# A change to a kernel

A Trainium2 kernel in Tile. Each change is traced through the code before it is run; then its result is given, and at the end why.

## The inputs

From the reference program:

~~~python
D_MODEL = 1024
BATCH = 1
SEQ = 128
DEPTH = 4
DEC_BATCH = 1
DEC_SEQ = 256
PAST_LEN = 128
GRID_W = 64
N_MIXERS = 3
N_LRU_LAYERS = (DEPTH + 2) // 3
N_SC_LAYERS = (DEPTH + 1) // 3
N_POOL_LAYERS = DEPTH // 3
D_RNN = D_MODEL
N_LRU_BLOCKS = 16
LRU_BLOCK = D_RNN // N_LRU_BLOCKS
LRU_CONV_W = 4
LRU_PAD_L = 2
LRU_PAD_R = 1
LRU_C = 8.0
SC_CONV_W = 3
POOL_WINDOWS = (2, 4, 8, 16)
N_POOL_GROUPS = 4
POOL_GROUP = D_MODEL // N_POOL_GROUPS
D_FF = 4 * D_MODEL
ALPHA = (2.0 * DEPTH) ** 0.25
BETA = (8.0 * DEPTH) ** -0.25
LN_EPS = 1e-5
kernel_name = 'hybrid_rglru_shortconv_pool_diffusion_step'
_drawn_inputs = setup_inputs
def setup_inputs(seed: int = 0) -> dict:
    key = jax.random.key(seed)
    ks = jax.random.split(key, 32)
    f32 = jnp.float32
    def nrm(k, shape, s):
        return jax.random.normal(k, shape, f32) * s
    u = jax.random.uniform(ks[20], (N_LRU_LAYERS, 2, D_RNN), f32, minval=0.9, maxval=0.999)
    sig = u ** (1.0 / LRU_C)
    lam = jnp.log(sig) - jnp.log1p(-sig)
    return {
        'x_prompt': nrm(ks[0], (BATCH, SEQ, D_MODEL), 1.0),
        'x_sample': nrm(ks[1], (DEC_BATCH, DEC_SEQ, D_MODEL), 1.0),
        'state_lru': nrm(ks[2], (DEC_BATCH, N_LRU_LAYERS, 2, D_RNN), 0.5),
        'c': nrm(ks[3], (DEC_BATCH, D_MODEL), 1.0),
        'c_ctx': nrm(ks[4], (D_MODEL,), 1.0),
        'w_mod': nrm(ks[5], (DEPTH, D_MODEL, 6 * D_MODEL), D_MODEL ** -0.5),
        'b_mod': nrm(ks[6], (DEPTH, 6 * D_MODEL), 0.02),
        'ln_g': 1.0 + nrm(ks[7], (DEPTH, 2, D_MODEL), 0.02),
        'ln_b': nrm(ks[8], (DEPTH, 2, D_MODEL), 0.02),
        'mlp_w1': nrm(ks[9], (DEPTH, D_MODEL, D_FF), D_MODEL ** -0.5),
        'mlp_b1': nrm(ks[10], (DEPTH, D_FF), 0.02),
        'mlp_w2': nrm(ks[11], (DEPTH, D_FF, D_MODEL), BETA * D_FF ** -0.5),
        'mlp_b2': nrm(ks[12], (DEPTH, D_MODEL), 0.02),
        'lru_w_in': nrm(ks[13], (N_LRU_LAYERS, D_MODEL, 2 * D_RNN), D_MODEL ** -0.5),
        'lru_conv_w': nrm(ks[14], (N_LRU_LAYERS, LRU_CONV_W, D_RNN), LRU_CONV_W ** -0.5),
        'lru_conv_b': nrm(ks[15], (N_LRU_LAYERS, D_RNN), 0.02),
        'lru_w_a': nrm(ks[16], (N_LRU_LAYERS, 2, N_LRU_BLOCKS, LRU_BLOCK, LRU_BLOCK), LRU_BLOCK ** -0.5),
        'lru_b_a': nrm(ks[17], (N_LRU_LAYERS, 2, D_RNN), 0.02),
        'lru_w_x': nrm(ks[18], (N_LRU_LAYERS, 2, N_LRU_BLOCKS, LRU_BLOCK, LRU_BLOCK), LRU_BLOCK ** -0.5),
        'lru_b_x': nrm(ks[19], (N_LRU_LAYERS, 2, D_RNN), 0.02),
        'lru_lambda': lam,
        'lru_w_out': nrm(ks[21], (N_LRU_LAYERS, D_RNN, D_MODEL), BETA * D_RNN ** -0.5),
        'sc_w_in': nrm(ks[22], (N_SC_LAYERS, D_MODEL, 3 * D_MODEL), D_MODEL ** -0.5),
        'sc_conv_w': nrm(ks[23], (N_SC_LAYERS, SC_CONV_W, D_MODEL), SC_CONV_W ** -0.5),
        'sc_w_out': nrm(ks[24], (N_SC_LAYERS, D_MODEL, D_MODEL), BETA * D_MODEL ** -0.5),
        'pool_w': nrm(ks[25], (N_POOL_LAYERS, N_POOL_GROUPS, POOL_GROUP, POOL_GROUP), BETA * POOL_GROUP ** -0.5),
        'pool_scale': 1.0 + nrm(ks[26], (N_POOL_LAYERS, D_MODEL), 0.1),
    }
def setup_inputs(seed=0):
    import zlib
    import numpy as np
    out = dict(_drawn_inputs(seed))
    spreads = {}
    factors = {'mlp_b1': 4.834, 'mlp_b2': 3.475, 'lru_b_a': 8.0, 'lru_b_x': 8.0, 'pool_scale': 3.84}
    for name, (base, spread) in spreads.items():
        noise = np.random.default_rng([zlib.crc32(name.encode()), seed]).standard_normal(out[name].shape)
        drawn = base * np.exp(spread * noise) if base else spread * noise
        out[name] = __import__('jax').numpy.asarray(drawn.astype(out[name].dtype))
    for name, factor in factors.items():
        out[name] = (out[name] * factor).astype(out[name].dtype)
    return out
~~~

## The kernel

This version passes the check below. Parts that the changes do not touch are left out, as marked.

~~~python
import heapq
import math
from contextlib import ExitStack
import numpy as np
import concourse.bass as bass
import concourse.tile as tile
from concourse import mybir
from concourse._compat import with_exitstack
F32 = mybir.dt.float32
F32R = mybir.dt.float32r
I32 = mybir.dt.int32
AF = mybir.ActivationFunctionType
ALU = mybir.AluOpType
P = 128
D = 1024
C = D // P
DEPTH = 4
TP = 128
TS = 256
T = TP + TS
DFF = 4 * D
ALPHA = (2.0 * DEPTH) ** 0.25
LN_EPS = 1e-5
GRID_W = 64
WINDOWS = (2, 4, 8, 16)
CONDS = ((0, TP), (TP, T))
LG = 388
LB = 392
LRU_SEG = ((0, TP, 0), (TP + 3, TP + 3 + TS, TP))
HG = 392
SCB = T + 3
PG = T + 8
PBUF = T + 24
BLK = 16
def ktouter(ms, kts):
    return [(k, m) for k in kts for m in ms]
def mouter(ms, kts):
    return [(k, m) for m in ms for k in kts]
K8 = list(range(8))
ORD_W1A = ktouter(range(4), K8) + mouter(range(4, 16), K8)
ORD_W1B = mouter(range(16, 32), K8)
ORD_W2 = [mouter(range(8), range(16 * h, 16 * h + 16)) for h in range(2)]
ORD_LIN = ktouter([8, 9, 0, 1], K8) + mouter([10, 11, 2, 3, 12, 13, 4, 5, 14, 15, 6, 7], K8)
_early, _late = range(6), (6, 7)
ORD_LOUT = (
    mouter(range(5), _early)
    + mouter([0], _late)
    + mouter([5], _early)
    + mouter([1, 2], _late)
    + mouter([6], _early)
    + mouter([3, 4, 5, 6], _late)
    + mouter([7], K8)
)
SC_M = [m for c in range(8) for m in (8 + c, 16 + c, c)]
ORD_SCIN = ktouter(SC_M[:4], K8) + mouter(SC_M[4:], K8)
ORD_OUT = mouter(range(8), K8)
ORD_POOL = [(2 * g + k, 2 * g + m) for g in range(4) for m in range(2) for k in range(2)]
SH1, SC1, G1, SH2, SC2, G2 = range(6)
ORD_MOD_PE = [
# ... lines 60 to 67 left out
ORD_MOD_DVE = [[(l, s) for s in (SH1, SC1, SC2)] for l in (1, 2, 3)]
MOD_PE = {v: i for i, v in enumerate(ORD_MOD_PE)}
MOD_DVE = {v: i for i, v in enumerate(sum(ORD_MOD_DVE, []))}
PCOLS = {}
# ... lines 72 to 94 left out
NPAR = _n
NEARLY = PCOLS["pos"][1]
NSCR = 12 * LB
RAW_BUFS = 4
W_BUFS = 4
@with_exitstack
def backbone_kernel(ctx, tc, xT, par, wmod0, wmodp, wmodv, w1, w2, lin, lgate, lout, scin, scout, poolw, y_out, st_out):
    nc = tc.nc
    act, vec, gp, pe = nc.scalar, nc.vector, nc.gpsimd, nc.tensor
    const = ctx.enter_context(tc.tile_pool(name="const", bufs=1))
    rawp = ctx.enter_context(tc.tile_pool(name="rawp", bufs=RAW_BUFS))
    wp = ctx.enter_context(tc.tile_pool(name="wp", bufs=W_BUFS))
    hidp = ctx.enter_context(tc.tile_pool(name="hidp", bufs=16))
    hp = ctx.enter_context(tc.tile_pool(name="hp", bufs=1))
    scr = ctx.enter_context(tc.tile_pool(name="scr", bufs=1))
    tmpp = ctx.enter_context(tc.tile_pool(name="tmpp", bufs=9))
    psp = ctx.enter_context(tc.tile_pool(name="psp", bufs=8, space=bass.MemoryType.PSUM))
    uid = [0]
    def nm(s):
        uid[0] += 1
        return f"{s}_{uid[0]}"
    def acc():
        return psp.tile([P, 512], F32, tag="acc", name=nm("acc"))
    def tmp(n=T):
        return tmpp.tile([P, LB], F32, tag="tmp", name=nm("tmp"))[:, :n]
    def cst(n, name, dt=F32):
        return const.tile([P, n], dt, tag=name, name=name)
    items = []
    def X(fn):
        items.append(("x", fn))
    def G(ap, fn):
        items.append(("g", ap, fn))
    def W(ap, tiles):
        raw = ["raw", ap, (len(tiles) + 7) // 8]
        for i in range(0, len(tiles), 8):
            items.append(("w", raw, i // 8, tiles[i : i + 8]))
    def SPLIT(*ks):
        items.append(("s", ks))
    tickno = [0]
    heap = []
    seq = [0]
    def defer(n, fn):
        seq[0] += 1
        heapq.heappush(heap, (tickno[0] + n, seq[0], fn))
    def tick():
        tickno[0] += 1
        while heap and heap[0][0] <= tickno[0]:
            heapq.heappop(heap)[2]()
    def flush():
        while heap:
            heapq.heappop(heap)[2]()
    def mm3(ps, hi, lo, xs, first, last, lazy=None):
        xhi, xlo = xs
        pe.matmul(ps, lhsT=hi, rhs=xhi, start=first, stop=False)
        pe.matmul(ps, lhsT=lo, rhs=xhi, start=False, stop=False)
        late = lambda: pe.matmul(ps, lhsT=hi, rhs=xlo, start=False, stop=last)
        if lazy is None:
            late()
        else:
            lazy.append(late)
    def linear(blocks, order, rhs, done, kt, wide=0, before=None):
        open_ = {}
        lazy, fin = [], []
        def make(i, k, m):
            def f(hi, lo):
                if before:
                    before(i)
                if m not in open_:
                    open_[m] = [acc(), 0]
                ps, cnt = open_[m]
                x = rhs(k, m)
                mm3(ps[:, : x[0].shape[-1]], hi, lo, x, cnt == 0, cnt == kt - 1, lazy if i < wide else None)
                open_[m][1] += 1
                if cnt == kt - 1:
                    del open_[m]
                    fin.append((m, ps))
                if i >= wide or i % 4 == 3:
                    for g in lazy:
                        g()
                    lazy.clear()
                    for a in fin:
                        done(*a)
                    fin.clear()
            return f
        for i in range(0, len(order), BLK):
            W(blocks[i // BLK], [make(i + t, k, m) for t, (k, m) in enumerate(order[i : i + BLK])])
    def split_hi_lo(src, hi, lo, on_lo=None):
        act.activation(hi, src, AF.Copy)
        (on_lo or vec).tensor_tensor(lo, src, hi.bitcast(F32), op=ALU.subtract)
    par_e = cst(NEARLY, "par_e")
    par_t = cst(NPAR, "par")
    def pv(name):
        a, b = PCOLS[name]
        return par_t[:, a:b]
    ones_s = cst(P, "ones_s")
    ones_m = cst(P, "ones_m")
    sil = const.tile([P, C, 32], F32, tag="sil", name="sil")
# ... lines 192 to 203 left out
    pick = cst(64, "pick")
    Xt = [cst(T, f"X{c}") for c in range(C)]
    modT = {}
    comb = {}
    def lnv(t, l, j):
        o = (l * 2 + j) * C * 2
        return t[:, o : o + C * 2]
    def col(t, c, k):
        i = 2 * c + k
        return t[:, i : i + 1]
    def lru_col(t, j, c, d):
        i = (j * C + c) * 2 + d
        return t[:, i : i + 1]
# ... lines 217 to 221 left out
        vec.tensor_scalar(sth, sth, 1.0, 0.5, op0=ALU.add, op1=ALU.mult)
# ... lines 223 to 244 left out
        vec.tensor_tensor(y, y, lam, op=ALU.max)
        vec.tensor_scalar(y, y, 85.0, -1.0, op0=ALU.min, op1=ALU.mult)
        vec.tensor_scalar(n, y, 1.4426950408889634, mag, op0=ALU.mult, op1=ALU.add)
# ... lines 248 to 253 left out
        vec.tensor_scalar(e.bitcast(I32), n.bitcast(I32), 23, None, op0=ALU.logical_shift_left)
        stt(e, q, 1.0, e, op0=ALU.add, op1=ALU.mult)
        vec.tensor_scalar(q, e, 2.0, None, op0=ALU.add)
        vec.reciprocal(q, q)
        vec.tensor_tensor(r, e, q, op=ALU.mult)
        vec.tensor_tensor(s2, r, r, op=ALU.mult)
# ... lines 260 to 266 left out
        vec.tensor_scalar(c8q, y, 2.0, None, op0=ALU.mult)
# ... lines 268 to 270 left out
    def gemv(l, v):
        src = wmodp[MOD_PE[l, v]]
        def chunk(k):
            def f(raw):
                if k == 0:
                    gps[0] = acc()
                for i in range(2):
                    for j in range(4):
                        pe.matmul(
                            gps[0][32 * j : 32 * j + 32, :256],
                            lhsT=sil[:, 2 * k + i, :],
                            rhs=raw[:, 1024 * i + 256 * j : 1024 * i + 256 * j + 256],
                            start=(k == 0 and i == 0),
                            stop=(k == 3 and i == 1),
                            tile_position=(0, 32 * j),
                        )
                if k == 3:
                    ps = gps[0]
                    def end():
                        collect(l, v, ps[:, :256], 0)
                        finish(l, v)
                    if in_tail[0]:
                        done_later.append(end)
                    else:
                        end()
            return f
        return [(src[k], chunk(k)) for k in range(4)]
    def collect(l, v, ps, c0):
        if (l, v) not in modT:
            modT[l, v] = const.tile([P, 2 * C], F32, tag=f"m{l % 2}{v}", name=f"m{l}{v}")
# ... lines 301 to 312 left out
    def finish(l, v):
        m = modT[l, v]
        n2 = 2 * C
        def ct(s):
            return const.tile([P, n2], F32, tag=f"{s}{l % 2}", name=f"{s}{l}")
# ... lines 318 to 344 left out
    def mac(vecs, first, step):
        t = scr.tile([P, NSCR], F32, tag="scr", name=nm("mac"))
        raw = [t[:, :2048], scr.tile([P, 6 * LB], F32, tag="xs", name=nm("macr"))]
        sums = [[t[:, 2048 + 1024 * i + 512 * k : 2560 + 1024 * i + 512 * k] for k in range(2)] for i in range(2)]
        blocks = [(v, h, b) for v in vecs for h in range(2) for b in range(2)]
        def fetch(i):
            if i < len(blocks):
                v, h, b = blocks[i]
                nc.sync.dma_start(raw[i % 2][:, :2048], wmodv[MOD_DVE[v], h, b])
        def one(i, q, k):
            a = sums[i // 2 % 2][k]
            x = raw[i % 2][:, 512 * q : 512 * q + 512]
            c = 4 * (i % 2) + q
            w = sil[:, c, k : k + 1]
            if c == 0:
                vec.tensor_scalar(a, x, w, None, op0=ALU.mult)
            else:
                vec.scalar_tensor_tensor(a, x, w, a, op0=ALU.mult, op1=ALU.add)
        def close(i):
            (l, v), h, _ = blocks[i]
            ps = acc()
            for k in range(2):
# ... lines 367 to 379 left out
        fetch(1)
        at = lambda n: first + int(n * step)
        for i in range(len(blocks)):
            for q in range(4):
                for k in range(2):
                    defer(at(8 * i + 2 * q + k), lambda a=(i, q, k): one(*a))
            defer(at(8 * i + 8) + 2, lambda i=i: fetch(i + 2))
            if i % 2 == 1:
                defer(at(8 * i + 8) + 10, lambda i=i: close(i))
    first_mod = const.tile([P, 32], F32, tag="m00", name="m00")
    first_ps = [None]
    def gemv_first(h):
        def chunk(k):
            def f(raw):
                if k == 0:
                    first_ps[0] = acc()
                for i in range(2):
                    for j in range(4):
                        pe.matmul(
                            first_ps[0][32 * j : 32 * j + 32, :256],
                            lhsT=sil[:, 2 * k + i, :],
                            rhs=raw[:, 1024 * i + 256 * j : 1024 * i + 256 * j + 256],
                            start=(k == 0 and i == 0),
                            stop=(k == 3 and i == 1),
                            tile_position=(0, 32 * j),
                        )
                if k == 3:
                    t = tmp(256)
                    vec.transpose(t, first_ps[0][:, :256])
                    sel = lambda x: x.rearrange("p (s c k) -> p s c k", s=2, k=2)[:, :, 4 * h : 4 * h + 4, :]
                    o = PCOLS["bmod0"][0]
                    vec.tensor_tensor(
                        sel(first_mod),
                        t.rearrange("p (s c k) -> p s c k", s=2, k=32)[:, :, :, 0:2],
                        sel(par_e[:, o : o + 32]),
                        op=ALU.add,
                    )
                    one = first_mod[:, 16 + 8 * h : 24 + 8 * h]
                    vec.tensor_scalar(one, one, 1.0, None, op0=ALU.add)
            return f
        return [(wmod0[h, k], chunk(k)) for k in range(4)]
    gq = [q for v in ORD_MOD_PE for q in gemv(*v)]
    gpos = [0]
    def GV(n):
        for _ in range(n):
            if gpos[0] < len(gq):
                G(*gq[gpos[0]])
                gpos[0] += 1
    def parking(back):
        fetch, use = park()
        items.insert(len(items) - back, ("x", fetch))
        return use
    def spread(start, n):
        n = min(n, len(gq) - gpos[0])
        body = items[start:]
        del items[start:]
        at = [(i + 1) * len(body) // (n + 1) for i in range(n)]
        for i, it in enumerate(body):
            while at and at[0] <= i:
                at.pop(0)
                GV(1)
            items.append(it)
        GV(len(at))
    hcur = {"first": []}
    def resid(c, ps, g, segs=((0, TP, 0), (TP, T, TP))):
        for k, (a, b, o) in enumerate(segs):
            n = b - a
            vec.scalar_tensor_tensor(
                Xt[c][:, o : o + n], ps[:, a:b], col(g, c, k), Xt[c][:, o : o + n], op0=ALU.mult, op1=ALU.add
            )
    def ln_evac(idx, segs=((0, TP, 0), (TP, T, TP)), fast=False, late=False):
        sq = {}
        held = []
        s2eng = vec if fast else gp
        def done(c, ps):
            resid(c, ps, comb["g", idx], segs)
            if c == 0:
                defer(1 if late else 3, shift)
            elif 0 in sq:
                stat(c)
            else:
                held.append(c)
        def shift():
            pss = acc()
            pe.matmul(pss[:, :T], lhsT=ones_s, rhs=Xt[0], start=True, stop=True)
            act.activation(ssb, pss[:, :T], AF.Copy)
            for i in range(2 if late else C):
                (vec if fast and i > 2 else gp).tensor_tensor(Xt[i], Xt[i], ssb, op=ALU.subtract)
            if late:
                hcur["late"] = True
                hcur["m"] = acc(), acc()
            sq[0] = True
            stat(0)
            for i in held:
                stat(i)
            held.clear()
        def stat(c):
            sq[c] = tmp()
            act.activation(sq[c], Xt[c], AF.Square)
            if late:
                for m, x in zip(hcur["m"], (Xt[c], sq[c])):
                    pe.matmul(m[:, :T], lhsT=ones_m, rhs=x, start=(c == 0), stop=(c == C - 1))
            elif c == 1:
                gp.tensor_tensor(s1t, Xt[0], Xt[1], op=ALU.add)
                s2eng.tensor_tensor(s2t, sq[0], sq[1], op=ALU.add)
            elif 1 < c < 7:
                gp.tensor_tensor(s1t, s1t, Xt[c], op=ALU.add)
                s2eng.tensor_tensor(s2t, s2t, sq[c], op=ALU.add)
            elif c == 7:
                hcur["sq7"] = sq[7]
            if c == 4:
                act.activation(warm, Xt[4][:, 0:1], AF.Abs_reciprocal_sqrt)
        return done
    def ln_tail(idx, dst, parked=None, ng=3, lazy=False):
        def stats_a():
            in_tail[0] = True
            if hcur.pop("late", None):
                return
            m1, m2 = acc(), acc()
            hcur["m"] = (m1, m2)
            pe.matmul(m1[:, :T], lhsT=ones_m, rhs=s1t, start=True, stop=False)
            pe.matmul(m2[:, :T], lhsT=ones_m, rhs=s2t, start=True, stop=False)
            pe.matmul(m1[:, :T], lhsT=ones_m, rhs=Xt[7], start=False, stop=True)
            pe.matmul(m2[:, :T], lhsT=ones_m, rhs=hcur["sq7"], start=False, stop=True)
        X(stats_a)
        if parked:
            X(parked)
        GV(ng)
        def tail():
            m1, m2 = (t[:, :T] for t in hcur["m"])
            msq, v, y0, w, r = tmp(), tmp(), tmp(), tmp(), tmp()
            def cen(c):
                vec.tensor_tensor(Xt[c], Xt[c], m1, op=ALU.subtract)
            act.activation(msq, m1, AF.Square)
            vec.scalar_tensor_tensor(v, m2, LN_EPS, msq, op0=ALU.add, op1=ALU.subtract)
            act.activation(y0, v, AF.Abs_reciprocal_sqrt)
            cen(0)
            vec.tensor_tensor(w, v, y0, op=ALU.mult)
            vec.scalar_tensor_tensor(w, w, -0.5, y0, op0=ALU.mult, op1=ALU.mult)
            done_r = vec.scalar_tensor_tensor(r, w, 1.5, y0, op0=ALU.add, op1=ALU.mult)
            hold = [None]
            def chunk(c):
                vec.tensor_tensor(Xt[c], Xt[c], r, op=ALU.mult)
                nxt = dst(c)
                if c + 2 < C:
                    cen(c + 2)
                if hold[0]:
                    hold[0]()
                hold[0] = nxt
                if c == C - 1 or (lazy and c % 2 == 1):
                    nxt()
                    hold[0] = None
            hcur["chunk"] = chunk
            hcur["first"] = []
            with tc.issue_after(done_r.ins):
                cen(1)
                if not lazy:
                    chunk(0)
                    with ExitStack() as es:
                        for ins in hcur["first"]:
                            es.enter_context(tc.issue_after(ins.ins))
                        chunk(1)
                    for c in range(2, C):
                        chunk(c)
                for f in done_later:
                    f()
                done_later.clear()
                in_tail[0] = False
        X(tail)
    def mod_h(c, src, gg, bb, out, offs=((0, TP), (TP, T)), on_vec=False):
        for k, (a, b) in enumerate(CONDS):
            o = offs[k][0]
            if on_vec:
                last = vec.tensor_scalar(
                    out[:, o : o + b - a], src[:, a:b], col(gg, c, k), col(bb, c, k), op0=ALU.mult, op1=ALU.add
                )
                hcur["first"] = [last]
            else:
                act.activation(
                    out[:, o : o + b - a], src[:, a:b], AF.Identity, bias=col(bb, c, k), scale=col(gg, c, k)
                )
    def h_pair(c, n):
        if c == 0:
            hcur["t"] = hp.tile([P, C * 2 * LB], F32R, tag="h", name=nm("h"))
        t = hcur["t"][:, c * 2 * LB : (c + 1) * 2 * LB]
        hcur[c] = (t[:, :n], t[:, LB : LB + n])
        return hcur[c]
    def new_h(c, h, n=T, lo_eng=None):
        hi, lo = h_pair(c, n)
        ins = act.activation(hi, h, AF.Copy)
        if c == 0:
            hcur["first"].append(ins)
        return lambda: (lo_eng or vec).tensor_tensor(lo, h, hi.bitcast(F32), op=ALU.subtract)
    def park(n=3):
        todo = gq[gpos[0] : gpos[0] + n]
        gpos[0] += len(todo)
        def fetch():
            if not todo:
                return
            t = hp.tile([P, C * 2 * LB], F32, tag="h", name=nm("park"))
            for i, q in enumerate(todo):
                v = t[:, i * BLK * P : (i + 1) * BLK * P]
                nc.sync.dma_start(v, q[0])
                parked.append((q[1], v))
        def use():
            for f, v in parked:
                f(v)
            parked.clear()
        parked = []
        return fetch, use
    def pad(t):
        for a, b in ((0, 2), (2 + TP, 5 + TP), (5 + T, HG)):
            gp.memset(t[:, a:b], 0.0)
        return (2, 0), (5 + TP, 0)
    def to_h(idx, kind):
        def dst(c):
            gg, bb = comb["h", idx]
            if kind == "pool":
                mod_h(c, Xt[c], gg, bb, pool_buf[c], offs=((8, 0), (16 + TP, 0)))
                fin = pool_stage(c)
            else:
                h = tmp(HG if kind == "lru" else T)
                mod_h(c, Xt[c], gg, bb, h, offs=pad(h) if kind == "lru" else CONDS, on_vec=(c == 0))
                fin = new_h(c, h, h.shape[-1])
            l, j = divmod(idx - 1, 2)
            g = lnv(ag, l, j)
            if j == 0:
                def update():
                    xb = comb["xb", idx]
                    for k, (a, b) in enumerate(CONDS):
                        gp.tensor_scalar(
                            Xt[c][:, a:b], Xt[c][:, a:b], col(g, c, k), col(xb, c, k), op0=ALU.mult, op1=ALU.add
                        )
                defer(16 + 6 * c, update)
            else:
                xb = lnv(ab, l, j)
                gp.tensor_scalar(Xt[c], Xt[c], col(g, c, 0), col(xb, c, 0), op0=ALU.mult, op1=ALU.add)
            if hcur.get("late"):
                gp.tensor_tensor(Xt[c], Xt[c], ssb, op=ALU.subtract)
            return fin
        return dst
    def final_y(c):
        g, b = lnv(pv("lng"), DEPTH - 1, 1), lnv(pv("lnb"), DEPTH - 1, 1)
        ins = act.activation(Xt[c], Xt[c], AF.Identity, bias=col(b, c, 0), scale=col(g, c, 0))
        if c == 0:
            hcur["first"] = [ins]
        nc.sync.dma_start(y_out[c], Xt[c])
        return lambda: None
    hrhs = lambda k, m: hcur[k]
    hid = {}
    def hslot(m, n=T):
        t = hidp.tile([P, 2 * LB], F32R, tag="hid", name=nm("hid"))
        hid[m] = (t[:, :n], t[:, n : 2 * n])
        return hid[m]
    def hraw():
        return hidp.tile([P, 2 * LB], F32, tag="hid", name=nm("hidf"))
    hidrhs = lambda k, m: hid[k % 16]
    def mlp(l, todo=()):
        if todo:
            X(lambda: mac(todo, 32, 4.4))
        def up(m, ps):
            i = PCOLS["b1"][0] + l * 32 + m
            r, q = tmp(), tmp()
            hi, lo = hslot(m % 16)
            act.activation(r, ps[:, :T], AF.Relu, bias=par_t[:, i : i + 1])
            act.activation(hi, r, AF.Square)
            vec.tensor_tensor(q, r, r, op=ALU.mult)
            vec.tensor_tensor(lo, q, hi.bitcast(F32), op=ALU.subtract)
        def down0(m, ps):
            resid(m, ps, comb["g", 2 * l + 1])
        linear([w1[l, i] for i in range(8)], ORD_W1A, hrhs, up, 8, wide=32)
        linear([w2[l, i] for i in range(8)], ORD_W2[0], hidrhs, down0, 16)
        linear([w1[l, 8 + i] for i in range(8)], ORD_W1B, hrhs, up, 8)
        linear([w2[l, 8 + i] for i in range(8)], ORD_W2[1], hidrhs, ln_evac(2 * l + 1), 16)
        return parking(12)
    def lru(l, j, ng):
        S = {}
        ring = [0]
        def alloc():
            S["y"] = [hslot(c, LG) for c in range(C)]
            t = scr.tile([P, NSCR], F32, tag="scr", name=nm("lru"))
            xs = scr.tile([P, 6 * LB], F32R, tag="xs", name=nm("xs"))
            at = [0]
            def take(n):
                at[0] += n
                return t[:, at[0] - n : at[0]]
            S["xst"] = [xs[:, 2 * LB * i : 2 * LB * (i + 1)] for i in range(3)]
            S["xct"] = [take(LB) for _ in range(4)]
            S["ring"] = [hraw() for _ in range(8)] + [take(2 * LB) for _ in range(2)]
            S["ggt"] = [take(LB) for _ in range(4)]
        def buf():
            ring[0] += 1
            return S["ring"][ring[0] % len(S["ring"])][:, : 2 * LG]
        def rec_done(c, ps):
            xc = S["xct"][c % 4][:, :LG]
# ... lines 675 to 677 left out
            def conv():
                vec.tensor_scalar(
                    xc, ps[:, 0:LG], par_t[:, w : w + 1], par_t[:, cb : cb + 1], op0=ALU.mult, op1=ALU.add
                )
                for k in range(1, 4):
                    vec.scalar_tensor_tensor(
                        xc, ps[:, k : k + LG], par_t[:, w + k : w + k + 1], xc, op0=ALU.mult, op1=ALU.add
                    )
            t = S["xst"][c % 3]
            S["xs", c] = (t[:, :LG], t[:, LG : 2 * LG])
            d = 4 if c == 1 else 0
            defer(1 + d, conv)
            defer(4 + d, lambda: act.activation(t[:, :LG], xc, AF.Copy))
            defer(
                4 + d,
                lambda: vec.tensor_tensor(t[:, LG : 2 * LG], xc, t[:, :LG].bitcast(F32), op=ALU.subtract),
            )
        def gates(g):
            def make(i):
                c, d, k = 2 * g + i // 4, (i // 2) % 2, i % 2
                def f(hi, lo):
                    if i % 4 == 0:
                        S["tr", c], S["ti", c] = buf(), buf()
                    ps = acc()[:, :LG]
                    mm3(ps, hi, lo, S["xs", c], True, True)
                    dst = S[("tr", "ti")[k], c][:, d * LG : (d + 1) * LG]
                    act.activation(dst, ps, AF.Tanh, scale=0.5, bias=lru_col((bah, bxh)[k], j, c, d))
                    if i == 7:
                        chain(g)
                return f
            W(lgate[j, g], [make(i) for i in range(8)])
# ... lines 709 to 712 left out
            def s_p(c):
                ti = S["ti", c]
                vec.scalar_tensor_tensor(
                    two(ti),
                    two(ti),
                    1.0,
                    S["xc", c].unsqueeze(1).to_broadcast([P, 2, LG]),
                    op0=ALU.add,
                    op1=ALU.mult,
                )
            def s_tau(c):
                S["tau", c] = buf()
                for d in range(2):
                    s = slice(d * LG, (d + 1) * LG)
                    cq = lru_col(c8q, j, c, d)
                    act.activation(S["tau", c][:, s], S["tr", c][:, s], AF.Tanh, scale=cq, bias=cq)
            def s_sqrt(c):
                act.activation(S["tau", c], S["tau", c], AF.Sqrt, scale=0.25)
                gp.tensor_tensor(S["ti", c], S["ti", c], S["tau", c], op=ALU.mult)
            def s_a(c):
                S["a", c] = buf()
                for d in range(2):
                    s = slice(d * LG, (d + 1) * LG)
                    ch = lru_col(c8h, j, c, d)
                    act.activation(S["a", c][:, s], S["tr", c][:, s], AF.Exp, scale=ch, bias=ch)
            def s_u(c):
                a, u = S["a", c], S["ti", c]
                vec.scalar_tensor_tensor(u, a, 1.0, u, op0=ALU.add, op1=ALU.mult)
                e = PCOLS["edge"][0] + (j * C + c) * 6
                gp.memset(gap(a), 0.0)
                gp.tensor_copy(gap(u), two(par_t[:, e : e + 6]))
            def s_scan(c):
                a, u, h = S["a", c], S["ti", c], S["tr", c]
                n = LG - 1
                vec.tensor_tensor_scan(h[:, :n], a[:, :n], u[:, :n], 0.0, op0=ALU.mult, op1=ALU.add)
                hb = PCOLS["h0b"][0] + j * C + c
                rev = lambda t: t[:, LG : LG + n][:, ::-1]
                vec.tensor_tensor_scan(rev(h), rev(a), rev(u), par_t[:, hb : hb + 1], op0=ALU.mult, op1=ALU.add)
            def s_sum(c):
                h = S["tr", c]
                hs = tmp(LG)
                gp.memset(hs[:, LG - 1 :], 0.0)
                gp.tensor_tensor(hs[:, : LG - 1], h[:, : LG - 1], h[:, LG : 2 * LG - 1], op=ALU.add)
                i = j * 16 + c
                gp.tensor_copy(st[:, i : i + 1], h[:, TP - 1 : TP])
                gp.tensor_copy(st[:, i + 8 : i + 9], h[:, LG : LG + 1])
                S["hs", c] = hs
            def s_y(c):
                gg = S["gg", c]
                vec.scalar_tensor_tensor(gg, gg, 0.5, S["hs", c], op0=ALU.mult, op1=ALU.mult)
                hi, lo = S["y"][c]
                split_hi_lo(gg, hi, lo)
# ... lines 765 to 776 left out
        def gate_done(c, ps):
            ps = ps[:, :LG]
            q, t = tmp(LG), tmp(LG)
            gg = S["ggt"][c % 4][:, :LG]
            S["gg", c] = gg
            k0 = 0.7978845608028654
            act.activation(q, ps, AF.Square, scale=math.sqrt(k0 * 0.044715))
            def poly():
                vec.scalar_tensor_tensor(q, q, k0, ps, op0=ALU.add, op1=ALU.mult)
            defer(1, poly)
            defer(3, lambda: act.activation(t, q, AF.Tanh))
            defer(4, lambda: vec.scalar_tensor_tensor(gg, t, 1.0, ps, op0=ALU.add, op1=ALU.mult))
        def in_done(m, ps):
            (rec_done if m >= 8 else gate_done)(m % 8, ps)
        def cut(n):
            out = part[: n]
            del part[:n]
            items.extend(out)
        def lrhs(k, m):
            hi, lo = hcur[k]
            return (hi, lo) if m >= 8 else (hi[:, 2 : 2 + LG], lo[:, 2 : 2 + LG])
        X(alloc)
        start = len(items)
        linear([lin[j, i] for i in range(8)], ORD_LIN, lrhs, in_done, 8, wide=32)
        part = items[start:]
        del items[start:]
        cut(5)
        gates(0)
        cut(3)
        gates(1)
        cut(4)
        gates(2)
        cut(3)
        gates(3)
        cut(1)
        spread(start + 4, ng)
        linear([lout[j, i] for i in range(4)], ORD_LOUT, lambda k, m: S["y"][k], ln_evac(2 * l, segs=LRU_SEG, fast=True), 8)
        return parking(6)
    def short_conv(l, ng=0):
        start = len(items)
        S = {}
        def alloc():
            S["y"] = [hslot(c) for c in range(C)]
            S["buf"] = [hraw() for _ in range(2)]
            S["cv"] = [hraw() for _ in range(2)]
            for t in S["buf"]:
                gp.memset(t[:, 0:1], 0.0)
                gp.memset(t[:, 129:130], 0.0)
                gp.memset(t[:, 386:387], 0.0)
        X(alloc)
        def done(m, ps):
            kind, c = divmod(m, 8)
            ps = ps[:, :T]
            buf, cv = S["buf"][c % 2], S["cv"][c % 2]
            if kind == 1:
                t = tmp()
                S["c", c] = t
                act.activation(t, ps, AF.Copy)
            elif kind == 2:
                t = S["c", c]
                for a, b, o in ((0, TP, 1), (TP, T, 2)):
                    vec.tensor_tensor(buf[:, a + o : b + o], t[:, a:b], ps[:, a:b], op=ALU.mult)
                w = PCOLS["scw"][0] + c * 3
                n = T + 1
                vec.tensor_scalar(cv[:, :n], buf[:, 0:n], par_t[:, w : w + 1], None, op0=ALU.mult)
                for k in range(1, 3):
                    vec.scalar_tensor_tensor(
                        cv[:, :n], buf[:, k : k + n], par_t[:, w + k : w + k + 1], cv[:, :n], op0=ALU.mult, op1=ALU.add
                    )
            else:
                t = tmp()
                for a, b, o in ((0, TP, 0), (TP, T, 1)):
                    vec.tensor_tensor(t[:, a:b], cv[:, a + o : b + o], ps[:, a:b], op=ALU.mult)
                hi, lo = S["y"][c]
                split_hi_lo(t, hi, lo)
        linear([scin[i] for i in range(12)], ORD_SCIN, hrhs, done, 8, wide=32)
        linear([scout[i] for i in range(4)], ORD_OUT, lambda k, m: S["y"][k], ln_evac(2 * l), 8)
        spread(start, ng)
        return parking(6)
    pool_buf = {}
# ... lines 857 to 870 left out
    def pool_stage(c):
# ... lines 872 to 878 left out
        elif win == 4:
            n = PBUF - 1
            vec.tensor_tensor(cs[:, 1 : 1 + n], b[:, :n], b[:, 1 : 1 + n], op=ALU.add)
            vec.tensor_tensor(s[:, :PG], cs[:, 1 + o : 1 + o + PG], cs[:, 3 + o : 3 + o + PG], op=ALU.add)
        else:
            vec.tensor_tensor_scan(
                cs[:, 1 : 1 + PBUF], pool_t["one"][:, :PBUF], b, 0.0, op0=ALU.mult, op1=ALU.add
            )
            vec.tensor_tensor(s[:, :PG], cs[:, o + win : o + win + PG], cs[:, o : o + PG], op=ALU.subtract)
# ... lines 888 to 895 left out
        return new_h(c, s[:, :PG], PG, lo_eng=gp)
    def pool_mix(l, ng):
        start = len(items)
        linear(
            [poolw],
            ORD_POOL,
            hrhs,
            ln_evac(2 * l, segs=((0, TP, 0), (TP + 8, PG, TP)), fast=True, late=True),
            2,
            before=lambda i: [hcur["chunk"](2 * (i // 4) + q) for q in range(2)] if i % 4 == 0 else None,
        )
        spread(start, ng)
    def first(h):
        p0 = PCOLS["pos"][0]
        view = lambda c: Xt[c][:, TP:].rearrange("p (r w) -> p r w", w=GRID_W)
        shp = [P, TS // GRID_W, GRID_W]
        fin = None
        for c in range(4 * h, 4 * h + 4):
            if h == 0:
                e = par_e[:, p0 + 4 * c : p0 + 4 * c + 4].unsqueeze(2)
            else:
                o = p0 + 16 + GRID_W * (c - 4)
                e = par_e[:, o : o + GRID_W].unsqueeze(1)
            vec.tensor_tensor(view(c), view(c), e.to_broadcast(shp), op=ALU.add)
        for c in range(4 * h, 4 * h + 4):
            t = tmp(HG)
            mod_h(c, Xt[c], first_mod[:, 16:], first_mod[:, :16], t, offs=pad(t), on_vec=(c % 4 == 0))
            f = new_h(c, t, HG)
            if fin:
                fin()
            fin = f
            gp.tensor_scalar(Xt[c], Xt[c], ALPHA, None, op0=ALU.mult)
        fin()
    def loads(*cs):
        for c in cs:
            nc.sync.dma_start(Xt[c], xT[c])
    g0, g1 = gemv_first(0), gemv_first(1)
    X(setup_params)
    G(*g0[0])
    X(lambda: loads(*range(4)))
    for q in g0[1:]:
        G(*q)
    X(lambda: first(0))
    SPLIT(0, 1)
    X(lambda: loads(*range(4, 8)))
    head = len(items)
    for q in g1:
        G(*q)
    X(lambda: first(1))
    SPLIT(2, 3, 4)
    X(lambda: nc.sync.dma_start(par_t, par))
    X(setup_late)
    tail0 = len(items)
    use = lru(0, 0, 12)
    move = [it for it in items[tail0:] if it[0] != "x"][:2]
    for it in move:
        items.remove(it)
    items[head + 2 : head + 2] = move[1:]
    items[head:head] = move[:1]
    ln_tail(1, to_h(1, "mm"), use)
    use = mlp(0, ORD_MOD_DVE[0])
    ln_tail(2, to_h(2, "mm"), use)
    use = short_conv(1)
    ln_tail(3, to_h(3, "mm"), use)
    use = mlp(1, ORD_MOD_DVE[1])
    X(pool_alloc)
    ln_tail(4, to_h(4, "pool"), use, lazy=True)
    pool_mix(2, 3)
    ln_tail(5, to_h(5, "mm"), ng=5)
    use = mlp(2, ORD_MOD_DVE[2])
    ln_tail(6, to_h(6, "lru"), use, ng=1)
    use = lru(3, 1, 0)
    ln_tail(7, to_h(7, "mm"), use, ng=1)
    use = mlp(3)
    ln_tail(8, final_y, use)
    X(lambda: nc.sync.dma_start(st_out, st))
    LEAD = W_BUFS - 1
    halves = [it for it in items if it[0] == "w"]
    index = {id(it): k for k, it in enumerate(halves)}
    auto = 2
    order = []
    def want(k):
        if k < len(halves) and halves[k][2] == 0:
            order.append(halves[k][1])
    for it in items:
        if it[0] == "g":
            order.append(it)
        elif it[0] == "s":
            for k in it[1]:
                want(k)
        elif it[0] == "w" and index[id(it)] >= auto:
            want(index[id(it)] + LEAD)
    raws = {}
    dptr = [0]
    def issue():
        if dptr[0] < len(order):
            it = order[dptr[0]]
            dptr[0] += 1
            t = rawp.tile([P, BLK * P], F32, tag="raw", name=nm("raw"))
            ap = it[1]
            nc.sync.dma_start(t[:, : ap.shape[-1]], ap)
            raws[id(it)] = t
    wt = {}
    split_done = set()
    def split_a(k):
        _, raw, i, _ = halves[k]
        hi = wp.tile([P, 1024], F32R, tag="whi", name=nm("whi"))
        lo = wp.tile([P, 1024], F32R, tag="wlo", name=nm("wlo"))
        wt[k] = (hi, lo)
        act.activation(hi, raws[id(raw)][:, i * 1024 : (i + 1) * 1024], AF.Copy)
    def split_b(k):
        _, raw, i, _ = halves[k]
        hi, lo = wt[k]
        vec.tensor_tensor(lo, raws[id(raw)][:, i * 1024 : (i + 1) * 1024], hi.bitcast(F32), op=ALU.subtract)
        split_done.add(k)
        if i + 1 == raw[2]:
            del raws[id(raw)]
            issue()
    started = False
    for it in items:
        if it[0] == "x":
            it[1]()
            if not started:
                for _ in range(RAW_BUFS):
                    issue()
# ... lines 1021 to 1041 left out
    flush()
def _pack(w, order):
    k, m = w.shape
    t = w.reshape(k // P, P, m // P, P)
    kk = np.array([o[0] for o in order])
    mm = np.array([o[1] for o in order])
    a = t[kk, :, mm, :].reshape(len(order) // BLK, BLK, P, P)
    return np.ascontiguousarray(a.transpose(0, 2, 1, 3).reshape(len(order) // BLK, P, BLK * P))
def _fm(a):
    a = np.asarray(a)
    return np.moveaxis(a.reshape(a.shape[:-1] + (a.shape[-1] // P, P)), -1, 0)
def _dup(a):
    return np.repeat(a[..., None], 2, axis=-1)
def _flat(a):
    return np.ascontiguousarray(a).reshape(P, -1)
def _pos_embed():
    nf = D // 4
    freq = np.exp(np.float32(-math.log(10000.0)) * np.arange(nf, dtype=np.float32) / np.float32(nf))
    out = []
    for n in (TS // GRID_W, GRID_W):
        ang = np.arange(n).astype(np.float32)[:, None] * freq
        e = np.concatenate([np.sin(ang), np.cos(ang)], axis=-1).astype(np.float32)
        out.append(_fm(e).transpose(0, 2, 1).reshape(P, -1))
    return np.concatenate(out, axis=1)
def _pool_edges():
    out = np.ones((4, 2, 8), np.float32)
    for g, w in enumerate(WINDOWS):
        t = np.arange(TP)
        cnt = np.clip(t + w - w // 2, 0, TP) - np.clip(t - w // 2, 0, TP)
        f = np.float32(w) / cnt.astype(np.float32)
        out[g, 0], out[g, 1] = f[:8], f[-8:]
    return np.ascontiguousarray(np.broadcast_to(out.reshape(1, -1), (P, 64)))
def _layout(i):
    a = {k: np.asarray(v) for k, v in i.items()}
    f = np.float32
    r = {}
    x = np.concatenate([a["x_prompt"][0], a["x_sample"][0]], axis=0)
    r["xT"] = np.ascontiguousarray(x.T).reshape(C, P, T)
    par = np.zeros((P, NPAR), f)
    def put(name, v):
        s, e = PCOLS[name]
        par[:, s:e] = _flat(v)
# ... lines 1084 to 1101 left out
    put("scw", _fm(a["sc_conv_w"][0]).transpose(0, 2, 1))
    put("psc", _dup(_fm(a["pool_scale"][0])))
    put("pedge", _pool_edges())
    r["par"] = par
    wm = a["w_mod"].reshape(DEPTH, C, P, 6, C, 4, 32)
    wp = [wm[l, :, :, s].reshape(4, 2, P, C, 4, 32).transpose(0, 2, 1, 4, 3, 5) for l, s in ORD_MOD_PE]
    r["wmodp"] = np.stack(wp).reshape(len(wp), 4, P, 2048)
    wv = [wm[l, :, :, s].reshape(2, 4, P, 2, 4, 4, 32).transpose(3, 0, 2, 1, 5, 4, 6) for l, s in sum(ORD_MOD_DVE, [])]
    r["wmodv"] = np.stack(wv).reshape(len(wv), 2, 2, P, 2048)
    w0 = wm[0, :, :, :2].reshape(4, 2, P, 2, 2, 4, 4, 32).transpose(4, 0, 2, 1, 6, 3, 5, 7)
    r["wmod0"] = np.ascontiguousarray(w0).reshape(2, 4, P, 2048)
    r["w1"] = np.stack([_pack(w, ORD_W1A + ORD_W1B) for w in a["mlp_w1"]])
    r["w2"] = np.stack([_pack(w, ORD_W2[0] + ORD_W2[1]) for w in a["mlp_w2"]])
    r["lin"] = np.stack([_pack(w, ORD_LIN) for w in a["lru_w_in"]])
    lg = np.zeros((2, 4, P, 2, 2, 2, P), f)
    for q, name in enumerate(("lru_w_a", "lru_w_x")):
        w = a[name].reshape(2, 2, 4, 2, 2, 64, 64)
        for b in range(2):
            lg[:, :, b * 64 : b * 64 + 64, :, :, q, b * 64 : b * 64 + 64] = w[:, :, :, :, b].transpose(0, 2, 4, 3, 1, 5)
    r["lgate"] = lg.reshape(2, 4, P, 1024)
    r["lout"] = np.stack([_pack(w, ORD_LOUT) for w in a["lru_w_out"]])
    r["scin"] = _pack(a["sc_w_in"][0], ORD_SCIN)
# ... lines 1124 to 1129 left out
_INS = ["xT", "par", "wmod0", "wmodp", "wmodv", "w1", "w2", "lin", "lgate", "lout", "scin", "scout", "poolw"]
def _build(arrays):
    import concourse.bacc as _bacc
    nc = _bacc.Bacc("TRN2", target_bir_lowering=False, num_devices=1, dynamic_dma_scratch_size=1024)
    args = [
        nc.dram_tensor(f"in_{n}", arrays[f"in_{n}"].shape, F32, kind="ExternalInput").ap() for n in _INS
    ]
    args.append(nc.dram_tensor("out_y", (C, P, T), F32, kind="ExternalOutput").ap())
    args.append(nc.dram_tensor("out_st", (P, 32), F32, kind="ExternalOutput").ap())
    with tile.TileContext(nc) as tc:
        backbone_kernel(tc, *args)
    return nc
def kernel(**inputs):
    from concourse.bass_utils import run_bass_kernel_spmd as _run
    lay = _layout(inputs)
    arrays = {f"in_{n}": np.ascontiguousarray(lay[n]) for n in _INS}
    nc = _build(arrays)
    r = _run(nc, [arrays], core_ids=[0])
    y = np.asarray(r.results[0]["out_y"]).reshape(D, T).T
    s = np.asarray(r.results[0]["out_st"]).reshape(P, 2, 2, C).transpose(1, 2, 3, 0).reshape(1, 2, 2, D)
    return (
        np.ascontiguousarray(y[:TP])[None],
        np.ascontiguousarray(y[TP:])[None],
        np.ascontiguousarray(s),
    )
~~~

## The check

Each version is built for the chip and then run in the instruction-level simulator with its race detector on. The run must end, and the outputs must be finite and agree with the reference within bounds. A version can fail by a data race, a semaphore race, a deadlock, NaN or inf, wrong values, a read of memory that it has not written, or a refusal by the build. The simulator fills memory that was never written with NaN and refuses most reads of bytes that still belong to an earlier tile. Tile gives a tile its slot at its first write; tiles of one tag take their slots in the order in which the code first writes them, while other ready work may be reordered; a deadlock over slots is found when the kernel is built.

## Change 1, to the kernel above

~~~diff
--- before.py
+++ after.py
@@ -40,7 +40,7 @@
 ORD_W1A = ktouter(range(4), K8) + mouter(range(4, 16), K8)
 ORD_W1B = mouter(range(16, 32), K8)
 ORD_W2 = [mouter(range(8), range(16 * h, 16 * h + 16)) for h in range(2)]
-ORD_LIN = ktouter([8, 9, 0, 1], K8) + mouter([10, 11, 2, 3, 12, 13, 4, 5, 14, 15, 6, 7], K8)
+ORD_LIN = ktouter([8, 9, 10, 0, 1, 2], K8) + mouter([11, 3, 12, 13, 4, 5, 14, 15, 6, 7], K8)
 _early, _late = range(6), (6, 7)
 ORD_LOUT = (
     mouter(range(5), _early)
@@ -152,7 +152,7 @@
             late()
         else:
             lazy.append(late)
-    def linear(blocks, order, rhs, done, kt, wide=0, before=None):
+    def linear(blocks, order, rhs, done, kt, wide=0, grp=4, before=None):
         open_ = {}
         lazy, fin = [], []
         def make(i, k, m):
@@ -168,7 +168,7 @@
                 if cnt == kt - 1:
                     del open_[m]
                     fin.append((m, ps))
-                if i >= wide or i % 4 == 3:
+                if i >= wide or i % grp == grp - 1:
                     for g in lazy:
                         g()
                     lazy.clear()
@@ -393,20 +393,21 @@
             def f(raw):
                 if k == 0:
                     first_ps[0] = acc()
-                for i in range(2):
+                for i in range(4):
                     for j in range(4):
+                        o = 512 * i + P * j
                         pe.matmul(
-                            first_ps[0][32 * j : 32 * j + 32, :256],
-                            lhsT=sil[:, 2 * k + i, :],
-                            rhs=raw[:, 1024 * i + 256 * j : 1024 * i + 256 * j + 256],
+                            first_ps[0][32 * j : 32 * j + 32, :P],
+                            lhsT=sil[:, 4 * k + i, :],
+                            rhs=raw[:, o : o + P],
                             start=(k == 0 and i == 0),
-                            stop=(k == 3 and i == 1),
+                            stop=(k == 1 and i == 3),
                             tile_position=(0, 32 * j),
                         )
-                if k == 3:
-                    t = tmp(256)
-                    vec.transpose(t, first_ps[0][:, :256])
-                    sel = lambda x: x.rearrange("p (s c k) -> p s c k", s=2, k=2)[:, :, 4 * h : 4 * h + 4, :]
+                if k == 1:
+                    t = tmp(P)
+                    vec.transpose(t, first_ps[0][:, :P])
+                    sel = lambda x: x.rearrange("p (s c k) -> p s c k", s=2, k=2)[:, :, 2 * h : 2 * h + 2, :]
                     o = PCOLS["bmod0"][0]
                     vec.tensor_tensor(
                         sel(first_mod),
@@ -414,10 +415,10 @@
                         sel(par_e[:, o : o + 32]),
                         op=ALU.add,
                     )
-                    one = first_mod[:, 16 + 8 * h : 24 + 8 * h]
+                    one = first_mod[:, 16 + 4 * h : 20 + 4 * h]
                     vec.tensor_scalar(one, one, 1.0, None, op0=ALU.add)
             return f
-        return [(wmod0[h, k], chunk(k)) for k in range(4)]
+        return [(wmod0[h, k], chunk(k)) for k in range(2)]
     gq = [q for v in ORD_MOD_PE for q in gemv(*v)]
     gpos = [0]
     def GV(n):
@@ -685,7 +686,7 @@
                     )
             t = S["xst"][c % 3]
             S["xs", c] = (t[:, :LG], t[:, LG : 2 * LG])
-            d = 4 if c == 1 else 0
+            d = (0, 4, 8)[c] if c < 3 else 0
             defer(1 + d, conv)
             defer(4 + d, lambda: act.activation(t[:, :LG], xc, AF.Copy))
             defer(
@@ -797,19 +798,19 @@
             return (hi, lo) if m >= 8 else (hi[:, 2 : 2 + LG], lo[:, 2 : 2 + LG])
         X(alloc)
         start = len(items)
-        linear([lin[j, i] for i in range(8)], ORD_LIN, lrhs, in_done, 8, wide=32)
+        linear([lin[j, i] for i in range(8)], ORD_LIN, lrhs, in_done, 8, wide=48, grp=6)
         part = items[start:]
         del items[start:]
-        cut(5)
+        cut(6)
         gates(0)
-        cut(3)
+        cut(2)
         gates(1)
         cut(4)
         gates(2)
         cut(3)
         gates(3)
         cut(1)
-        spread(start + 4, ng)
+        spread(start + 6, ng)
         linear([lout[j, i] for i in range(4)], ORD_LOUT, lambda k, m: S["y"][k], ln_evac(2 * l, segs=LRU_SEG, fast=True), 8)
         return parking(6)
     def short_conv(l, ng=0):
@@ -910,16 +911,16 @@
         view = lambda c: Xt[c][:, TP:].rearrange("p (r w) -> p r w", w=GRID_W)
         shp = [P, TS // GRID_W, GRID_W]
         fin = None
-        for c in range(4 * h, 4 * h + 4):
-            if h == 0:
+        for c in (2 * h, 2 * h + 1):
+            if h < 2:
                 e = par_e[:, p0 + 4 * c : p0 + 4 * c + 4].unsqueeze(2)
             else:
                 o = p0 + 16 + GRID_W * (c - 4)
                 e = par_e[:, o : o + GRID_W].unsqueeze(1)
             vec.tensor_tensor(view(c), view(c), e.to_broadcast(shp), op=ALU.add)
-        for c in range(4 * h, 4 * h + 4):
+        for c in (2 * h, 2 * h + 1):
             t = tmp(HG)
-            mod_h(c, Xt[c], first_mod[:, 16:], first_mod[:, :16], t, offs=pad(t), on_vec=(c % 4 == 0))
+            mod_h(c, Xt[c], first_mod[:, 16:], first_mod[:, :16], t, offs=pad(t), on_vec=(c % 2 == 0))
             f = new_h(c, t, HG)
             if fin:
                 fin()
@@ -929,29 +930,36 @@
     def loads(*cs):
         for c in cs:
             nc.sync.dma_start(Xt[c], xT[c])
-    g0, g1 = gemv_first(0), gemv_first(1)
     X(setup_params)
-    G(*g0[0])
-    X(lambda: loads(*range(4)))
-    for q in g0[1:]:
-        G(*q)
+    use = lru(0, 0, 12)
+    body = items[1:]
+    del items[1:]
+    items.append(body.pop(0))
+    early = [it for it in body if it[0] == "w"][:6]
+    def start(h):
+        q = gemv_first(h)
+        G(*q[0])
+        X(lambda: loads(2 * h, 2 * h + 1))
+        G(*q[1])
+    start(0)
     X(lambda: first(0))
     SPLIT(0, 1)
-    X(lambda: loads(*range(4, 8)))
-    head = len(items)
-    for q in g1:
-        G(*q)
+    start(1)
+    items.append(early[0])
     X(lambda: first(1))
-    SPLIT(2, 3, 4)
+    SPLIT(2, 3)
+    items.append(early[1])
+    start(2)
+    items.append(early[2])
+    X(lambda: first(2))
+    SPLIT(4, 5)
+    items.append(early[3])
+    start(3)
     X(lambda: nc.sync.dma_start(par_t, par))
     X(setup_late)
-    tail0 = len(items)
-    use = lru(0, 0, 12)
-    move = [it for it in items[tail0:] if it[0] != "x"][:2]
-    for it in move:
-        items.remove(it)
-    items[head + 2 : head + 2] = move[1:]
-    items[head:head] = move[:1]
+    X(lambda: first(3))
+    items.extend(early[4:])
+    items.extend(it for it in body if it not in early)
     ln_tail(1, to_h(1, "mm"), use)
     use = mlp(0, ORD_MOD_DVE[0])
     ln_tail(2, to_h(2, "mm"), use)
@@ -972,7 +980,7 @@
     LEAD = W_BUFS - 1
     halves = [it for it in items if it[0] == "w"]
     index = {id(it): k for k, it in enumerate(halves)}
-    auto = 2
+    auto = 3
     order = []
     def want(k):
         if k < len(halves) and halves[k][2] == 0:
@@ -1108,8 +1116,8 @@
     r["wmodp"] = np.stack(wp).reshape(len(wp), 4, P, 2048)
     wv = [wm[l, :, :, s].reshape(2, 4, P, 2, 4, 4, 32).transpose(3, 0, 2, 1, 5, 4, 6) for l, s in sum(ORD_MOD_DVE, [])]
     r["wmodv"] = np.stack(wv).reshape(len(wv), 2, 2, P, 2048)
-    w0 = wm[0, :, :, :2].reshape(4, 2, P, 2, 2, 4, 4, 32).transpose(4, 0, 2, 1, 6, 3, 5, 7)
-    r["wmod0"] = np.ascontiguousarray(w0).reshape(2, 4, P, 2048)
+    w0 = wm[0, :, :, :2].reshape(2, 4, P, 2, 4, 2, 4, 32).transpose(4, 0, 2, 1, 6, 3, 5, 7)
+    r["wmod0"] = np.ascontiguousarray(w0).reshape(4, 2, P, 2048)
     r["w1"] = np.stack([_pack(w, ORD_W1A + ORD_W1B) for w in a["mlp_w1"]])
     r["w2"] = np.stack([_pack(w, ORD_W2[0] + ORD_W2[1]) for w in a["mlp_w2"]])
     r["lin"] = np.stack([_pack(w, ORD_LIN) for w in a["lru_w_in"]])
~~~

### Trace

1. The hunks in order.
 - `ORD_LIN`: six outputs k-outer (8, 9, 10, 0, 1, 2), then ten m-outer.
 - `linear`: a `grp` argument sets when lazy matmuls and `done` run; it touches "acc" banks and "whi" tiles.
 - `gemv_first`: chunks of four K blocks, 128 columns, two chunks per quarter h.
 - `rec_done`: delay d is 0, 4, 8 for c = 0, 1, 2.
 - `lru`: `wide=48, grp=6`, cuts 6, 2, 4, 3, 1, and spread from start + 6.
 - `first` and `loads`: two channels per call.
 - Head: starts, splits and the first six lin halves are interleaved.
 - `auto = 3`.
 - `_layout`: `wmod0` gets shape (4, 2, P, 2048).

2. Order of lin. A half is 8 tiles, so the 48 wide tiles are halves 0 to 5. Half 0 has k = 0 for i = 0..5 and k = 1 for i = 6, 7. Half 1 has k = 1, 2; half 2 has k = 2, 3; half 3 has k = 4, 5; half 4 has k = 5, 6; half 5 has k = 6, 7. In the new head `early[0]` follows `first(0)`, which makes h 0 and 1. `early[1]` and `early[2]` follow `first(1)`, `early[3]` follows `first(2)`, and `early[4:]` follow `first(3)`. Each `hcur[k]` therefore exists when `rhs` is called.

3. Do lazy matmuls outlive their weight slot? The lazy ones of i = 6, 7 read half 0's `hi` and are issued at i = 11, inside half 1. Half 4 takes half 0's slot (four slots), and `SPLIT(4, 5)` comes after `early[2]`. Half 5 needs half 1's slot, whose i = 12..15 matmuls are issued at i = 17 in half 2, also before. Half 2 ends at i = 23 with 23 % 6 = 5, so nothing is carried out of it. The slots are safe.

4. PSUM banks. The six wide accumulators and one `first_ps` make seven of eight. At i = 47 all six wide ones go to `done`, and their readers depend on none of the later accumulators. No cycle shows here.

5. Splits. Halves 0 to 5 are split by the three `SPLIT` items. Half 3 is the first with index >= `auto`, and it wants 3 + 3 = 6. No half is missed and none is split twice. `loads` and `first` cover c = 0..7 in pairs, and the position branch `h < 2` covers c = 0..3, as before.

6. When do the gate inputs come into being? The last k of m = 8, 9, 10, 0, 1, 2 lies at i = 42..47. `fin` is emptied only when `i % grp == grp - 1`, so at i = 47, the last tile of half 5. There `rec_done` sets the name `S["xs", 0]`, but the bytes come from `defer(4 + d, lambda: act.activation(t[:, :LG], xc, AF.Copy))`: four ticks later for c = 0 and eight for c = 1.

7. What stands between i = 47 and gates(0)? `cut(6)` emits exactly halves 0 to 5 and `gates(0)` follows. Could `spread` put gemv items between? Its body has 14 items (4 gate blocks and 10 lin halves) and n = 12, so the first position is 1 * 14 // 13 = 1. `gates(0)` is at index 0 and keeps its place. In the head, `items.extend(early[4:])` is followed by the rest of `body`, which begins with `gates(0)`. Nothing intervenes.

8. How fast do ticks run? The main loop's lines are left out, but `mac(todo, 32, 4.4)` gives a scale: three vectors make 12 blocks of 8 steps, and 32 + 96 * 4.4 is about 454 ticks, against 512 weight tiles in one `mlp`. That fits one tick per tile. In the version before, the wide part ended at tile 31, `cut(5)` put the eight tiles of m = 10 before `gates(0)`, and the delays 4 and 8 just fitted into them.

9. `gates(0)` by hand with that rate. The tick after i = 47 runs conv for c = 0. Gate tile 0 has c = 0 and calls `mm3(ps, hi, lo, S["xs", c], True, True)`, which reads `xst[0]` with one tick gone. Tiles 1 and 2 read at two and three ticks. The copy comes only at the fourth. Even at two ticks per tile, tile 0 would be too early. For c = 1 the write is at tick 8 and gate tile 4 reads at about tick 5.

10. Might other code have written these bytes? `xs` is a fresh tile of tag "xs" from `alloc`, and in the printed lines only the deferred copy and subtract write it. Tile derives dependencies from the order in which instructions are issued, so a read issued first waits for no later write. The matmul has no producer, and the tile has no slot at that point, since slots come at the first write.

11. The other gate blocks. `gates(1)` follows halves 6 (m = 11) and 7 (m = 3). c = 3 has eight ticks and needs four; c = 2, with d = 8, is written at tick 12, while gates(0) and two halves give 24. `gates(2)` and `gates(3)` keep their gaps. Only `gates(0)` is early. `lru(3, 1, 0)` repeats the same sequence, after a further full use.

12. The `wmod0` layout. `wm[0, :, :, :2]` is (8, 128, 2, 8, 4, 32). The new reshape keeps K as (4, 2), and the transpose gives [h 4][4][P][2][j 4][s 2][c 2][32], which is four K chunks of P rows with 1024 values each. Reshaped to (4, 2, P, 2048), every new row joins two adjacent partition rows of one chunk. Row p = 0 of chunk 0 holds partitions 0 and 1 of K blocks 0 and 1. The kernel takes `raw[:, 512 * i ...]` as block 4k + i at partition p, with `sil[:, 4 * k + i, :]`. K would have to be split (2, 4). The shift and scale of layer 0 are therefore wrong on any schedule: finite wrong values, were the run to reach the comparison.

13. The rest of `gemv_first`. The vector transpose of [128, 128] gives s = 2, c = 2, k = 32 views, `sel` picks channels 2h and 2h + 1, and `one` covers columns 16 + 4h to 20 + 4h. These agree. Start and stop fall on the first and last K block of each column group.

14. Weighing. Two faults stand. The layout error gives wrong numbers at the end. The gate matmuls read `xs` before any write to it is issued, and that is met while building or early in the simulation, so it ranks first. A builder that turns the slotless read into a cycle or a refusal would move the class, and the left-out loop keeps a small doubt about ticks. The forecast is a failure by a read of unwritten tile memory, with wrong values as the next candidate.

Verdict before the run: it reads memory that it has not written, or goes out of bounds (chance of passing: 2 in 100).

### Result

The version read memory that it had not written, or went out of bounds.

~~~text
RuntimeError: Attempt to read data for sbuf tensor xs_14_133 (id: 46) accessed memory that's uninitialized
~~~

## Trying a fix

Steps 6 to 10 found it: `xs_14_133` is the "xs" tile of `lru(0, 0, 12)`, `nm`'s fourteenth name; 46 is its id. `gates(0)` needs eight ticks first, supplied without moving lin; `gates(1)` regains its lost eight. Step 12's `wmod0` split is mended too.

~~~diff
--- before.py
+++ after.py
@@ -803,6 +803,8 @@
         del items[start:]
         cut(6)
+        X(lambda: [tick() for _ in range(8)])
         gates(0)
         cut(2)
+        X(lambda: [tick() for _ in range(8)])
         gates(1)
         cut(4)
@@ -1118,4 +1120,5 @@
     r["wmodv"] = np.stack(wv).reshape(len(wv), 2, 2, P, 2048)
     w0 = wm[0, :, :, :2].reshape(2, 4, P, 2, 4, 2, 4, 32).transpose(4, 0, 2, 1, 6, 3, 5, 7)
+    w0 = wm[0, :, :, :2].reshape(2, 4, P, 2, 4, 2, 4, 32).transpose(4, 0, 2, 1, 6, 3, 5, 7)
     r["wmod0"] = np.ascontiguousarray(w0).reshape(4, 2, P, 2048)
     r["w1"] = np.stack([_pack(w, ORD_W1A + ORD_W1B) for w in a["mlp_w1"]])
~~~

Eight ticks issue both copies and subtracts before `gates(0)`; c = 3 still replaces `xst[0]` only after those reads. The gaps to the gate blocks become 8, 24, 32 and 24 ticks, as in the passing kernel, which protects the ten-buffer ring. The corrected axes give rows of 4 * 4 * 128 = 2048 values. Lazy matmuls carried from halves 3 and 4, and left-out lines, remain the risk of a slot deadlock or a hidden fault. Chance of passing: 84 in 100.

The patched version passed the check.

The patched version passes and was not run on a chip. The first eight ticks cure the fault; change 1 had left no lin matmul between the wide part and `gates(0)`, and the patch puts none back. At one tick per tile "`gates(0)` needs eight ticks" is false: c = 0 needs four before gate tile 0, and c = 1 needs eight before gate tile 4, of which tiles 0 to 3 supply four. The second eight come after `gates(0)` and have no part in the cure. Whether the ring needs them, the name count and the gaps rest on left-out lines. "Step 12's `wmod0` split is mended too" is false: the added `w0` line repeats the changed one.

## Why change 1 failed

The rule is from the code and the message: a read issued before its write gets no producer. A deferred write therefore has to be issued, here by enough ticks, before its first reader is issued, whatever name is already set. Before the change, m = 10's half between tile 31 and `gates(0)` supplied the ticks. A chip is harmed too, since the matmul would take stale SBUF.

The trace in hindsight. Steps 6, 7 and 9 decided it, with the right cause. Step 12 is false: "The new reshape keeps K as (4, 2)". The changed line reads `reshape(2, 4, P, 2, 4, 2, 4, 32)`, so each `wmod0` row holds 4 K blocks of 512 values, 2048 in all, as `raw[:, o : o + P]` expects. Step 14's "Two faults stand" is false: one stands. The patched version computes `w0` a second time with the same axes and passes.

Steps 8 and 9 rest on a guess about the left-out loop, one tick per tile, and the message fits it. Step 10's "the tile has no slot at that point" is not confirmed: the message is of a read of uninitialized memory in a named tensor, and shows no refusal over slots.

To carry over. When a change moves the tile at which `done` runs, or a consumer block with `cut`, count the ticks from that tile to the first read against the `defer` delays. When filling the gap, check which rotating buffer the filler's own deferred writes use.
